# A change to a kernel

A Trainium2 kernel in Tile. Each change is traced through the code before it is run; then its result is given, and at the end why.

## The inputs

From the reference program:

~~~python
D_MODEL = 2048
BATCH = 1
SEQ = 256
DEPTH = 1
HGRN_WIDTH = D_MODEL // 2
HGRN_HEAD_DIM = 128
HGRN_HEADS = HGRN_WIDTH // HGRN_HEAD_DIM
CHUNK = 64
ATTN_WIDTH = D_MODEL - HGRN_WIDTH
ATTN_HEAD_DIM = 128
ATTN_HEADS = ATTN_WIDTH // ATTN_HEAD_DIM
ATTN_KV_HEADS = 2
KV_WIDTH = ATTN_KV_HEADS * ATTN_HEAD_DIM
WINDOW = 128
ATTN_BLOCK = 128
KEY_SPAN = ATTN_BLOCK + 2 * WINDOW
REL_BUCKETS = 32
REL_MAX_DIST = 128
D_FF = 5632
EPS = 1e-6
NEG_INF = -1e30
IN_SPLITS = (HGRN_WIDTH, HGRN_WIDTH, HGRN_WIDTH, HGRN_WIDTH, HGRN_WIDTH, ATTN_WIDTH, KV_WIDTH, KV_WIDTH)
IN_COLS = sum(IN_SPLITS)
kernel_name = "hymba_hgrn2_swa_macaron_sandwich"
_drawn_inputs = setup_inputs
def setup_inputs(seed: int = 0) -> dict:
    key = jax.random.key(seed)
    ks = jax.random.split(key, 20)
    f32 = jnp.float32
    def w(k, shape, fan_in):
        return jax.random.normal(k, shape, f32) * fan_in ** -0.5
    def gain(k, shape):
        return 1.0 + 0.02 * jax.random.normal(k, shape, f32)
    return {
        "x": jax.random.normal(ks[0], (BATCH, SEQ, D_MODEL), f32),
        "pre_norm_ffn1": gain(ks[1], (DEPTH, D_MODEL)),
        "post_norm_ffn1": gain(ks[2], (DEPTH, D_MODEL)),
        "w_ffn1_gate_up": w(ks[3], (DEPTH, D_MODEL, 2 * D_FF), D_MODEL),
        "w_ffn1_down": w(ks[4], (DEPTH, D_FF, D_MODEL), D_FF),
        "pre_norm_mix": gain(ks[5], (DEPTH, D_MODEL)),
        "post_norm_mix": gain(ks[6], (DEPTH, D_MODEL)),
        "w_mix_in": w(ks[7], (DEPTH, D_MODEL, IN_COLS), D_MODEL),
        "hgrn_lower_bounds_fwd": 0.1 * jax.random.normal(ks[8], (DEPTH + 1, HGRN_WIDTH), f32),
        "hgrn_lower_bounds_bwd": 0.1 * jax.random.normal(ks[9], (DEPTH + 1, HGRN_WIDTH), f32),
        "hgrn_out_norm": gain(ks[10], (DEPTH, HGRN_WIDTH)),
        "attn_sink": 0.5 * jax.random.normal(ks[11], (DEPTH, ATTN_HEADS), f32),
        "w_mix_out": w(ks[12], (DEPTH, HGRN_WIDTH + ATTN_WIDTH, D_MODEL), HGRN_WIDTH + ATTN_WIDTH),
        "pre_norm_ffn2": gain(ks[13], (DEPTH, D_MODEL)),
        "post_norm_ffn2": gain(ks[14], (DEPTH, D_MODEL)),
        "w_ffn2_gate_up": w(ks[15], (DEPTH, D_MODEL, 2 * D_FF), D_MODEL),
        "w_ffn2_down": w(ks[16], (DEPTH, D_FF, D_MODEL), D_FF),
        "rel_bias_table": 0.5 * jax.random.normal(ks[17], (REL_BUCKETS, ATTN_HEADS), f32),
    }
def setup_inputs(seed=0):
    import zlib
    import numpy as np
    out = dict(_drawn_inputs(seed))
    spreads = {}
    factors = {'post_norm_ffn1': 3.557,
     'post_norm_mix': 3.98,
     'hgrn_out_norm': 11.974,
     'attn_sink': 86.2,
     'pre_norm_ffn2': 17.918,
     'post_norm_ffn2': 96.523,
     'rel_bias_table': 2.712}
    for name, (base, spread) in spreads.items():
        noise = np.random.default_rng([zlib.crc32(name.encode()), seed]).standard_normal(out[name].shape)
        drawn = base * np.exp(spread * noise) if base else spread * noise
        out[name] = __import__('jax').numpy.asarray(drawn.astype(out[name].dtype))
    for name, factor in factors.items():
        out[name] = (out[name] * factor).astype(out[name].dtype)
    return out
~~~

## The kernel

This version passes the check below. Parts that the changes do not touch are left out, as marked.

~~~python
import math
from contextlib import ExitStack
import numpy as np
import concourse.bass as bass
import concourse.tile as tile
from concourse import mybir
from concourse.masks import make_identity
from concourse._compat import with_exitstack
F32 = mybir.dt.float32
F32R = mybir.dt.float32r
U8 = mybir.dt.uint8
I32 = mybir.dt.int32
# ... lines 13 to 16 left out
P = 128
D = 2048
T = 256
DFF = 5632
KT = D // P
EPS = 1e-6
# ... lines 23 to 63 left out
):
    nc = tc.nc
    const = ctx.enter_context(tc.tile_pool(name="const", bufs=1))
    xp = ctx.enter_context(tc.tile_pool(name="xp", bufs=1))
    rawp = ctx.enter_context(tc.tile_pool(name="rawp", bufs=3))
    hip = ctx.enter_context(tc.tile_pool(name="hip", bufs=5))
    lop = ctx.enter_context(tc.tile_pool(name="lop", bufs=5))
    psum = ctx.enter_context(tc.tile_pool(name="psum", bufs=4, space=bass.MemoryType.PSUM))
    dram = ctx.enter_context(tc.tile_pool(name="dram", bufs=1, space=bass.MemoryType.DRAM))
    uid = [0]
    def nm(s):
        uid[0] += 1
        return f"{s}_{uid[0]}"
    def pa():
        return psum.tile([P, 512], F32, tag="pa", name=nm("pa"))
    def pb():
# ... lines 80 to 89 stand in the diff
    make_identity(nc, ident)
    ones = const.tile([P, P], F32, tag="ones", name="ones")
    nc.vector.memset(ones, 1.0)
    mhalf = const.tile([P, 4], F32, tag="mhalf", name="mhalf")
    nc.vector.memset(mhalf, -0.5)
    stat = ctx.enter_context(tc.tile_pool(name="stat", bufs=4))
    stat.tile([P, 104], F32, tag="line", name="line", bufs=1)
    idle = stat.tile([P, 512], BF16, tag="jk", name="idle", bufs=1)
    nc.vector.memset(idle, 0.0)
    def busy(n):
        bank = pb()
        for i in range(n):
            nc.tensor.matmul(bank, idle[:, 0:P], idle, start=(i == 0), stop=(i == n - 1))
    xin_cm = tc.tile_pool(name="xin", bufs=1, reuse_waits="tile")
    first_in = xin_cm.__enter__().tile([P, KT + KT * T], F32, tag="xin", name="xin")
    gain1 = first_in[:, 0:KT]
    xin = first_in[:, KT:].rearrange("p (k t) -> p k t", k=KT)
    def load_columns(k, n):
        a, b = (KT if k else 0), KT
        part = slice(a + k * T, b + (k + n) * T)
        nc.sync.dma_start(first_in[:, part], x_columns[:, part])
# ... lines 111 to 113 left out
    load_columns(0, 1)
# ... lines 115 to 117 left out
    rs2, two, rest = (scales[:, 2 * i : 2 * i + 2] for i in range(3))
    ratio = scales[:, 6:7]
    def fetch_tile(raw, src):
        for i in range(2):
            part = slice(i * 1024, (i + 1) * 1024)
            nc.sync.dma_start(raw[:, part], src[:, part])
    def add_second(raw, src):
        nc.gpsimd.dma_start(raw[:, 0:1024], src[:, 512:1536], accum_op=ALU.add)
    def load(src):
        raw = rawp.tile([P, 2048], F32, tag="raw", name=nm("raw"))
        fetch_tile(raw, src)
        return raw
    def split_load(src):
        return split(load(src))
    def split(raw, hp=hip, lp=lop, middle=None):
        hs, ls = [], []
        for i in range(2):
            if i and middle:
                middle()
            h, l = split_half(raw, i, hp, lp)
            hs.append(h)
            ls.append(l)
        return hs, ls
    def split_half(raw, i, hp=hip, lp=lop):
        part = raw[:, i * 1024 : (i + 1) * 1024]
        h = hp.tile([P, 1024], F32R, tag="h", name=nm("h"))
        l = lp.tile([P, 1024], F32R, tag="l", name=nm("l"))
        split_act(h, l, part)
        return h, l
    def split_act(hi, lo, src):
        nc.scalar.copy(hi, src)
        nc.vector.tensor_tensor(lo, src, hi.bitcast(F32), ALU.subtract)
    def rsqrt_of(ssq, scale, eps):
        tot = stat.tile([P, 1], F32, tag="tot", name=nm("tot"))
        nc.vector.tensor_reduce(tot, ssq, axis=AX.X, op=ALU.add)
        v = stat.tile([P, 1], F32, tag="v", name=nm("v"))
        nc.vector.tensor_scalar(v, tot, scale, eps, ALU.mult, ALU.add)
        r = stat.tile([P, 1], F32, tag="r", name=nm("r"))
        nc.gpsimd.tensor_tensor(r, v, mhalf[:, 0:1], ALU.pow)
# ... lines 157 to 168 left out
    def turn(m, q):
        bank = pa() if m == 0 else pb()
        for j in range(4):
            k = q * 4 + j
            nc.tensor.transpose(
                bank[:, j * P : (j + 1) * P], res["X"][:, m, k * P : (k + 1) * P], ident
# ... lines 175 to 177 left out
    def take_views(m, q, gain, xt, bank, js=range(4)):
        for j in js:
# ... lines 180 to 182 left out
            yield src, gain[:, k : k + 1], hi, lo
# ... lines 184 to 186 left out
    def take_lo(*a):
        for src, g, hi, lo in take_views(*a):
            nc.vector.scalar_tensor_tensor(
                lo, src, g, hi.bitcast(F32), ALU.mult, ALU.subtract
# ... lines 191 to 194 left out
    def pre_stats():
        with tc.issue_after(last["act"].ins):
            pre_stats_now()
    squared = {}
    def square_x(m, q):
        if m not in squared:
            squared[m] = (stat.tile([P, 4], F32, tag="ssq", name=nm("ssq")), set())
        ssq, done = squared[m]
        if q not in done:
            done.add(q)
            jk = stat.tile([P, 512], BF16, tag="jk", name=nm("jk"), bufs=1)
            nc.scalar.activation(
                jk, res["X"][:, m, q * 512 : (q + 1) * 512], AF.Square, accum_out=ssq[:, q : q + 1]
            )
    def pre_stats_now():
        for m in range(2):
            for q in range(4):
                square_x(m, q)
            r = rsqrt_of(squared.pop(m)[0], 1.0 / D, EPS)
            last["rs2"] = nc.vector.tensor_copy(rs2[:, m : m + 1], r)
    def power_and_rest():
        for part, a, b in ((two, 0x7F800000, 0), (rest, 0x007FFFFF, 0x3F800000)):
            nc.vector.tensor_scalar(
                part.bitcast(I32), rs2.bitcast(I32), a, b, ALU.bitwise_and, ALU.bitwise_or
            )
        nc.vector.tensor_scalar(
            ratio.bitcast(I32),
            two[:, 0:1].bitcast(I32),
            0x7F800000,
            0x7F800000,
            ALU.bitwise_and,
            ALU.bitwise_xor,
        )
        nc.vector.tensor_scalar(ratio, ratio, two[:, 1:2], 0.5, ALU.mult, ALU.mult)
        nc.vector.tensor_scalar(rest[:, 1:2], rest[:, 1:2], two[:, 0:1], None, ALU.mult)
        nc.vector.tensor_copy(rest[:, 0:1], rs2[:, 0:1])
    def spread_begin(factor, n=2):
        ps = pb()
        for m in range(n):
            nc.vector.tensor_scalar(
                R[:, m * P : (m + 1) * P], ident, factor[:, m : m + 1], None, ALU.mult
            )
        nc.tensor.matmul(ps[:, : n * P], ones, R[:, : n * P], start=True, stop=True)
        return ps[:, : n * P]
    def spread(factor=rs2, n=2):
        nc.vector.tensor_copy(R[:, : n * P], spread_begin(factor, n))
    def xcol(xt, k, part=None):
        t = xt[k // 8][:, k % 8]
        if part is None:
            return t.rearrange("p a t -> p (a t)")
        return t[:, part, :]
    def proj_T_pieces(c0, xt, slot):
        for kh in range(2):
            hs, ls = split_load(mix_tile("T", c0, kh))
# ... lines 249 to 251 left out
            def big(kk, f):
                k = kh * 8 + kk
                nc.tensor.matmul(
                    slot[f], weights(hs, kk, f), xcol(xt, k), start=(k == 0), stop=(k == KT - 1)
                )
            def small(kk, f):
                nc.tensor.matmul(
                    slot[f][:, 0:T],
                    weights(ls, kk, f),
# ... lines 261 to 273 left out
    class LeadN:
        def __init__(self, c0, slot):
            self.c0, self.slot = c0, slot
        def load(self):
            raws = [load(mix_tile("N", self.c0, kc)) for kc in range(2)]
            self.parts = [split(raws[0]), ([], [])]
            self.late = raws[1]
        def more(self, i):
            for part, of in zip(self.parts[1], split_half(self.late, i)):
                part.append(of)
        def pieces(self, m, xt):
            for k in range(8):
                hs, ls = self.parts[k // 4]
                products_N(xt, self.slot, m, k, hs[k % 4 // 2], ls[k % 4 // 2], k % 2 * 512, 512)
                if k % 2:
                    yield
# ... lines 290 to 298 left out
    def proj_N_pieces(c0, xt, slot):
        for kc in range(4):
            hs, ls = split_load(mix_tile("N", c0, kc))
            for m in range(2):
                for kk in range(4):
                    i = kk // 2
                    products_N(xt, slot, m, kc * 4 + kk, hs[i], ls[i], kk % 2 * 512, 512)
# ... lines 306 to 314 left out
    class Blocks:
        ahead = None
        rooms = 4
        def __init__(self, tiles, sums):
            self.tiles, self.sums = tiles, sums
        def begin(self, order, c=None):
            self.order, self.pos, self.seen = order, 0, {}
            self.c = c or [[pa(), pa()], [pb(), pb()]]
            self.p = None
            self.mixed = {u for u in order if u in self.sums}
            at = [i for i, u in enumerate(order) if u in self.mixed]
            some = len(at)
            plain = len(order) - some
# ... lines 328 to 330 left out
            self.of = {}
            for i in range(4):
                self.of["p", i] = 3 * some
                self.of["c", i // 2, i % 2] = 6 * plain + (3 * some if i < 3 else 0)
        def bank(self, at):
            return self.p[at[1]] if at[0] == "p" else self.c[at[1]][at[2]]
        def three(self, at, ah, al, h, l):
            for lhs, rhs in ((ah, h), (ah, l), (al, h)):
                n = self.seen.get(at, 0) + 1
                self.seen[at] = n
                ends = self.of[at] - (self.rest if at[0] == "c" else 0)
                nc.tensor.matmul(
# ... lines 343 to 346 left out
                    stop=n in (ends, self.of[at]),
                    skip_group_check=n > ends,
                )
        def plain(self, u, hs, ls, m, n, k):
            a = self.tiles[u]
            ms = slice(m * P, (m + 1) * P)
            o = (n ^ k) * 512
            cs = slice(o, o + 512)
            self.three(("c", m, n), a[:, k, 0, ms], a[:, k, 1, ms], hs[k][:, cs], ls[k][:, cs])
        def loaded(self, u):
            return load(self.source(u))
        def one_block(self):
            return (
                p.tile([P, 1024], F32R, tag=t, name=nm(t))[:, 0:512]
                for p, t in ((hip, "h"), (lop, "l"))
            )
        def products(self, u, first, lower, upper, last, order=range(7)):
            if not self.p:
                self.p = [pa(), pa(), pb(), pb()]
# ... lines 366 to 411 left out
        def begin_next(self):
            if len(self.ahead) == 1:
                self.ahead.append(self.loaded(self.ahead[0]))
            else:
                self.ahead += split_half(self.ahead[1], 0)
        def work(self, upto, among=None):
            while self.pos < upto:
                u = self.order[self.pos]
                if u in self.mixed:
                    v = self.order[self.pos + 1]
                    if v not in self.mixed and self.pos + 1 < upto:
# ... lines 423 to 426 left out
                else:
                    if self.ahead:
                        _, raw, h, l = self.ahead
                        self.ahead = None
                        hs, ls = zip((h, l), split_half(raw, 1))
                    else:
                        hs, ls = split(self.loaded(u))
                    self.play(u, hs, ls, among)
                self.pos += 1
        def play(self, u, hs, ls, among=None):
            if self.pos == self.after + 1 and not self.within:
# ... lines 438 to 440 left out
            if self.pos in (self.after, self.after + 1):
                places.sort(key=lambda at: at[1:])
            fold = self.fold() if self.within and self.pos == self.after else None
            for i, (k, m, n) in enumerate(places):
# ... lines 445 to 448 left out
                self.plain(u, hs, ls, m, n, k)
# ... lines 450 to 452 left out
    class Pairs(Blocks):
# ... lines 454 to 456 left out
        def __init__(self, w, orders, tiles, sums, room, gain_src, keep=(), near=()):
            super().__init__(tiles, sums)
# ... lines 459 to 461 left out
            self.ssq = [
                stat.tile([P, 4], F32, tag="ssqr", name=nm("ssqr"), bufs=2) for _ in range(2)
# ... lines 464 to 470 left out
        def source(self, u):
            return Pairs.part(self.w, u, self.now)
        @staticmethod
        def part(w, u, now):
# ... lines 475 to 479 left out
        def left_sums(self, u):
# ... lines 481 to 490 left out
            split_act(w[:, :, 0, :], w[:, :, 1, :], self.sums[u])
# ... lines 492 to 499 left out
        def half_gain(self, pool):
            pg = pool.tile([P, 1024], F32, tag="pg", name=nm("pg"), bufs=1)
            cs = slice(self.now * 1024, (self.now + 1) * 1024)
            nc.sync.dma_start(pg, self.gain_src[0:1, cs].broadcast_to([P, 1024]))
# ... lines 504 to 521 left out
        def squares(self, m, n):
            jk = stat.tile([P, 512], BF16, tag="jk", name=nm("jk"), bufs=1)
            q = 2 * self.now + n
            nc.scalar.activation(
                jk, self.c[m][n], AF.Square, accum_out=self.ssq[m][:, q : q + 1]
            )
        def gains(self, m, n, dst=None):
            if dst is None:
                dst = self.y[m, 2 * self.now + n]
            nc.vector.tensor_tensor(
                dst, self.c[m][n], self.pg[:, n * 512 : (n + 1) * 512], ALU.mult
# ... lines 533 to 536 left out
        def second_run(self):
            for m in range(2):
                for n in range(2):
                    self.squares(m, n)
                    self.gains(m, n)
            self.run(1)
        def hold(self, n, raw=None):
            self.held = self.held or []
            order = self.orders[1]
            for _ in range(n):
                u = order[len(order) - self.HELD + len(self.held)]
                raw = raw or load(self.source(u))
                self.held.append((u, *split(raw, hp=self.post, lp=self.post)))
                raw = None
        def fold_after(self, pos):
            self.after = pos
            self.rest = 6 * (len(self.order) - pos - 1)
        def finish(self, mul, post, new_x=None, gain=None, lead=None):
# ... lines 555 to 558 left out
            if self.held is None:
# ... lines 560 to 565 left out
            X = res["X"]
            if lead:
                lead.load()
            r = [None, None]
            y = self.y
            def products(m, n, part):
                for u, k, hs, ls in [
                    (u, k, hs, ls) for u, hs, ls in held for k in range(2)
                ][part]:
                    self.plain(u, hs, ls, m, n, k)
            def squares(m, n):
                self.squares(m, n)
                if n == 1:
                    r[m] = rsqrt_of(self.ssq[m], 1.0 / (D * mul * mul), EPS / (mul * mul))
            gains = self.gains
            def update(m, q):
                sl = slice(q * 512, (q + 1) * 512)
                nc.vector.scalar_tensor_tensor(
                    X[:, m, sl], y[m, q], r[m], X[:, m, sl], ALU.mult, ALU.add
                )
            def most(m):
                part = stat.tile([P, 1], F32, tag="tot", name=nm("most"))
                nc.vector.tensor_reduce(part, self.ssq[m][:, 0:3], axis=AX.X, op=ALU.add)
                v = stat.tile([P, 1], F32, tag="v", name=nm("v"))
                nc.vector.tensor_scalar(
                    v, part, 1.0 / (D * mul * mul), EPS / (mul * mul), ALU.mult, ALU.add
                )
                return v
            def rest_of(m, v):
                squares_only(m, 1)
                nc.vector.scalar_tensor_tensor(
                    v, self.ssq[m][:, 3:4], 1.0 / (D * mul * mul), v, ALU.mult, ALU.add
                )
                r[m] = stat.tile([P, 1], F32, tag="r", name=nm("r"))
                nc.gpsimd.tensor_tensor(r[m], v, mhalf[:, 0:1], ALU.pow)
            squares_only = self.squares
            def update_aside(m, q):
                sl = slice(q * 512, (q + 1) * 512)
                nc.scalar.mul(y[m, q], y[m, q], r[m])
                nc.gpsimd.tensor_tensor(X[:, m, sl], X[:, m, sl], y[m, q], ALU.add)
            ordered = {mybir.EngineType.PE, mybir.EngineType.DVE, mybir.EngineType.Activation}
            every = slice(None)
            if gain is None:
                def store(m, q):
                    sl = slice(q * 512, (q + 1) * 512)
                    nc.sync.dma_start(out[0, m * P : (m + 1) * P, sl], X[:, m, sl])
# ... lines 612 to 614 left out
                def last_part(q, a, b):
                    at = slice(q * 512 + a, q * 512 + b)
                    nc.vector.scalar_tensor_tensor(
                        X[:, 1, at], y[1, q][:, a:b], r[1], X[:, 1, at], ALU.mult, ALU.add
                    )
                    nc.sync.dma_start(out[0, P : 2 * P, at], X[:, 1, at])
                with tc.manual_schedule(engines=ordered):
                    products(0, 0, every)
                    squares(0, 0)
                    gains(0, 0)
                    products(0, 1, every)
                    squares(0, 1)
                    gains(0, 1)
                    products(1, 0, every)
                    squares(1, 0)
# ... lines 630 to 641 left out
                    nc.scalar.dma_start(out[0, P : 2 * P, 0:512], X[:, 1, 0:512])
# ... lines 643 to 649 left out
            def hi(m, q):
                take_hi(m, q, gain, xt, banks[m, q])
            def lo(m, q, js=range(4)):
                take_lo(m, q, gain, xt, banks[m, q], js)
            with tc.manual_schedule(engines=ordered):
                products(0, 0, every)
                squares(0, 0)
                gains(0, 0)
                lead.more(0)
                products(0, 1, every)
                squares(0, 1)
                lead.more(1)
# ... lines 662 to 665 left out
                squares(1, 0)
                gains(1, 0)
                products(1, 1, slice(0, 3))
                turned(0, 0)
                hi(0, 0)
                products(1, 1, slice(3, None))
                lo(0, 0, (0, 1))
                turned(0, 1)
                squares(1, 1)
                hi(0, 1)
                square_x(0, 0)
                square_x(0, 1)
# ... lines 678 to 684 left out
                first, second = lead.pieces(0, xt), lead.pieces(1, xt)
# ... lines 686 to 693 left out
                square_x(1, 0)
                square_x(1, 1)
# ... lines 696 to 707 left out
    def post_pool():
        return tc.tile_pool(name=nm("post"), bufs=4, reuse_waits="tile")
# ... lines 710 to 725 left out
    def even_half(x):
        x = x.rearrange("p k i t -> p (k i) t")[:, :, P:T]
        return nc.vector.tensor_tensor(
            x, x.bitcast(F32), R[:, None, 0:P].to_broadcast([P, 4, P]), ALU.mult
        )
    class Gated(Blocks):
# ... lines 732 to 740 left out
        def source(self, u, g=None):
            g = self.g if g is None else g
            return self.w[g, u]
        def left_sums(self, u):
            return self.sums[u]
        def plan(self):
            self.here = {g: MIXED_IN if g > 1 else MIXED_IN[:3] for g in range(1, NG)}
            for u in self.here[1]:
                self.sums.setdefault(u, None)
# ... lines 750 to 755 left out
            self.raws, self.firsts, self.split_of = {}, {}, {}
            self.lasting = []
            for pool, n in ((rawp, 3), (self.room, 2)):
                for _ in range(n):
                    raw = pool.tile([P, 2048], F32, tag="raw", name=nm("raw"), bufs=n)
                    if pool is rawp:
                        self.lasting.append(raw)
                    self.load_next(raw)
        def load_next(self, raw):
            if self.wanted:
                g, u = self.wanted.pop(0)
                fetch_tile(raw, self.source(u, g))
                self.raws[g, u] = raw
            elif any(raw is one for one in self.lasting):
                self.next_stage(raw)
        def prepare(self, g, u):
            if u not in self.here.get(g, ()):
                return
            raw = self.raws[g, u]
            h, l = (self.room.tile([P, 512], F32R, tag=t, name=nm(t), bufs=3) for t in ("h1", "l1"))
            split_act(h, l, raw[:, 0:512])
            add_second(raw, self.source(u, g))
            self.firsts[g, u] = h, l
        def splits(self, g, u):
            raw = self.raws[g, u]
            got = self.split_of[g, u] = []
            if (g, u) in self.firsts:
                b11, b12, b22, b21 = (raw[:, i * 512 : (i + 1) * 512] for i in range(4))
                got.append(split_half(raw, 1))
# ... lines 785 to 787 left out
                got.append(split_half(raw, 0))
                yield
                got.append(split_half(raw, 1))
                self.load_next(raw)
            else:
                got.append(split_half(raw, 0))
                yield
                got.append(split_half(raw, 1))
                self.load_next(raw)
            yield
        def take(self, g, u):
            got = self.split_of.pop((g, u))
            del self.raws[g, u]
# ... lines 801 to 805 left out
            hs, ls = zip(*got)
            return [
                (lambda k=k, m=m, n=n: self.plain(u, hs, ls, m, n, k))
# ... lines 809 to 815 left out
        def load(self):
            raws = [load(self.source(u)) for u in range(2)]
            self.parts = [split(raws[0]), ([], [])]
            self.late = raws[1]
        def more(self, i):
            for part, of in zip(self.parts[1], split_half(self.late, i)):
                part.append(of)
        def piece(self, u, k, m):
            for n in range(2):
                self.plain(u, *self.parts[u], m, n, k)
        def pieces(self, m, xt):
            self.see(xt)
            for u in range(2):
                for k in range(2):
# ... lines 830 to 836 stand in the diff
            early_cm = tc.tile_pool(name=nm("he"), bufs=NU - LATE - AWAY, reuse_waits="tile")
            early = early_cm.__enter__()
            room_cm = tc.tile_pool(name=nm("gx"), bufs=1, reuse_waits="tile")
            gated.room = room_cm.__enter__()
            hts, sums, away = [], {}, {}
            where_X_was = []
            def room_for(tag):
                return work.tile([P, 512], F32, tag=tag, name=nm(tag))
            def sums_room(u):
                n = MIXED.index(u)
                if n == 0:
                    where_X_was.append(xp.tile([P, 8, 4, P], F32, tag="X", name=nm("sums")))
                return where_X_was[0][:, n]
# ... lines 850 to 863 left out
            def sums_in(u):
# ... lines 865 to 872 left out
                split_act(w[:, :, 0, :], w[:, :, 1, :], ws)
                gated.sums[u] = w
# ... lines 875 to 880 left out
            def units(c, scale):
# ... lines 882 to 886 left out
                def times(m):
                    z = zs[m]
                    nc.vector.scalar_tensor_tensor(
                        z, c[m][1], scale[:, m : m + 1], z, ALU.mult, ALU.mult
# ... lines 891 to 900 left out
                for j in range(2):
                    bank = (pa, pb)[j]()
# ... lines 903 to 911 left out
                for bank in banks:
                    g = len(hts)
                    u = bank.rearrange("p (k t) -> p k t", k=2)
                    if g in MIXED_EARLY:
                        u = room_for("z").rearrange("p (k t) -> p k t", k=2)
                        nc.scalar.copy(u.rearrange("p k t -> p (k t)"), bank)
                    pool = early if AWAY <= g < NU - LATE else late
                    ht = pool.tile([P, 2, 2, T], F32R, tag="ht", name=nm("ht"))
                    split_act(ht[:, :, 0, :], ht[:, :, 1, :], u)
                    hts.append(ht)
                    if g in MIXED_EARLY:
                        sums[g] = sums_of(u, sums_room(g))
                yield
# ... lines 925 to 931 stand in the diff
                if u == 5:
                    gated.work(u + 1, lambda: spread(ratio, 1))
                else:
                    gated.work(u + 1)
                if u == 4:
                    power_and_rest()
                for done in {5: (0, 1, 2, 3, 4), 6: (5, 6), 7: (7,)}.get(u, ()):
                    even(done)
                    if done in MIXED_IN[:2]:
                        sums_in(done)
                if u == 7:
                    sums_in(MIXED_IN[2])
                if u == 5 and aside:
                    aside()
# ... lines 946 to 1009 left out
            coming = [i for _, i in in_order]
            raws, firsts, got = {}, {}, {}
# ... lines 1012 to 1014 left out
            def load_down(raw):
                if coming and (coming[0] < NU + 19 or any(raw is one for one in gated.lasting)):
                    i = coming.pop(0)
                    r, u = steps[i]
                    fetch_tile(raw, Pairs.part(w_dn, u, r))
                    raws[i] = raw
# ... lines 1021 to 1023 left out
            def first_block(i):
                firsts[i] = tuple(rows.one_block())
                split_act(*firsts[i], blocks(raws[i])[0])
            def prepare(i):
                if i < len(steps) and steps[i][1] in added[steps[i][0]]:
                    r, u = steps[i]
                    first_block(i)
                    add_second(raws[i], Pairs.part(w_dn, u, r))
            def splits(i):
# ... lines 1033 to 1035 left out
                raw = raws[i]
                parts = got[i] = []
                b11, b12, b22, b21 = blocks(raw)
                if not as_seven(r, u):
                    parts.append(split_half(raw, 0))
                    yield
                    parts.append(split_half(raw, 1))
# ... lines 1043 to 1053 left out
                parts.append(split_half(raw, 1))
# ... lines 1055 to 1058 left out
                parts.append(split_half(raw, 0))
                yield
                parts.append(split_half(raw, 1))
                load_down(raw)
                yield
            def products(i, among=None):
                r, u = steps[i]
                rows.pos = i - r * NU
                del raws[i]
                if as_seven(r, u):
                    rows.products(u, firsts.pop(i), *got.pop(i))
                else:
                    rows.play(u, *zip(*got.pop(i)), among)
                rows.pos += 1
            waiting = units(gated.c, rs2)
            some(waiting, 2)
            with tc.manual_schedule():
# ... lines 1076 to 1096 left out
                for u in (*MIXED[8:], 17):
                    sums[u] = None
                rows = Pairs(w_dn, orders, hts, sums, work, post_gain, near=MIXED[:2])
# ... lines 1100 to 1105 left out
                    load_down(back.tile([P, 2048], F32, tag="raw", name=nm("raw"), bufs=2))
# ... lines 1107 to 1112 left out
                for i in range(2, 2 * NU - Pairs.HELD):
# ... lines 1114 to 1123 left out
                    if i == NU + 18:
                        rows.hold(1, raws[2 * NU - 2])
# ... lines 1126 to 1128 left out
                    if i in again_at:
                        sums[again_at[i]] = sums_again(again_at[i])
                    if i == 8:
                        rows.half_gain(far["pool"])
                    if i == NU - 1:
                        sums[19] = None
# ... lines 1135 to 1138 left out
                rows.hold(1, raws[2 * NU - 1])
                for _ in fold:
                    pass
            return rows.finish(
                mul=0.5, post=post, new_x=again, gain=gain, lead=lead
            )
    def two_banks():
        return [[pa(), pa()], [pb(), pb()]]
    gated = Gated(w_ffn1_gate_up, two_banks())
    xt = new_xt()
    gated.see(xt)
    with tc.manual_schedule():
        def taken(ks):
            for k in ks:
                hi, lo = (xt[k // 8][:, k % 8, i] for i in range(2))
                g = gain1[:, k : k + 1]
                last["act"] = nc.scalar.mul(hi, xin[:, k], g)
                nc.vector.scalar_tensor_tensor(
                    lo, xin[:, k], g, hi.bitcast(F32), ALU.mult, ALU.subtract
                )
        raw = rawp.tile([P, 2048], F32, tag="raw", name=nm("raw"))
        first = gated.source(0)
        def arrive(i, eng=nc.sync):
            part = slice(i * 512, (i + 1) * 512)
            eng.dma_start(raw[:, part], first[:, part])
        h, l = (
            p.tile([P, 1024], F32R, tag=t, name=nm(t)) for p, t in ((hip, "h"), (lop, "l"))
        )
# ... lines 1167 to 1220 stand in the diff
        nc.gpsimd.dma_start(cols, vectors)
        tab = stat.tile([REL_BUCKETS, HEADS], F32, tag="tab", name="tab", bufs=1)
        nc.gpsimd.dma_start(tab, rel_bias_table)
        rows = rawp.tile([P, 2048], F32, tag="raw", name="bias_rows")
        oh = rows[0:REL_BUCKETS, 0:REL_W]
        ng = rows[0:HEADS, REL_W : 2 * REL_W]
        vec = rows[0:HEADS, 2 * REL_W : 3 * REL_W]
        nc.gpsimd.dma_start(oh, onehot)
        nc.gpsimd.dma_start(ng, negwin)
        bps = pb()
        nc.tensor.matmul(bps[0:HEADS, :], tab, oh, start=True, stop=True)
        nc.vector.tensor_tensor(vec, bps[0:HEADS, :], ng, ALU.add)
        row = dram.tile([HEADS, REL_W], F32, tag="row", name="row")
        nc.gpsimd.dma_start(row, vec)
        later["flat"] = row.rearrange("a r -> (a r)")
    def again_from(src):
        def again():
            res["X"] = new_X()
            for m in range(2):
                nc.sync.dma_start(res["X"][:, m, :], src[m * P : (m + 1) * P, :])
        return again
    kvbanks = [pa(), pa()]
    xt = ffn(
        gated,
        w_ffn1_down,
        post_norm_ffn1,
        again_from(x[0]),
# ... lines 1248 to 1253 stand in the diff
        nc.sync.dma_start(between[m * P : (m + 1) * P, :], res["X"][:, m, :])
    with ExitStack() as s2:
        keepy = s2.enter_context(tc.tile_pool(name="keepy", bufs=1, reuse_waits="tile"))
        mid_cm = tc.tile_pool(name="mid", bufs=1, reuse_waits="tile")
        mid = mid_cm.__enter__()
        scanm = mid.tile([P, 512], BF16, tag="scanm", name="scanm")
        nc.gpsimd.memset(scanm, 1.0)
        sv = scanm.rearrange("p (n c) -> p n c", c=P)
        nc.gpsimd.memset(sv[:, :, 0:1], 0.0)
        trif = mid.tile([P, 512], F32, tag="q", name="trif")
        nc.sync.dma_start(trif, trimask)
        tri = mid.tile([P, 512], U8, tag="tri", name="tri")
# ... lines 1266 to 1277 left out
        def lower_bounds():
            nc.vector.tensor_tensor(e1, e0, e1, ALU.add)
            nc.vector.reciprocal(e1, e1)
            nc.vector.tensor_tensor(lb, e0, e1, ALU.mult)
            nc.vector.tensor_scalar(oml, lb, -1.0, 1.0, ALU.mult, ALU.add)
# ... lines 1283 to 1287 left out
        room = xp.tile([P, 2, 2048], F32, tag="X", name=nm("vr"))
        token_sums = {}
        class Columns(Blocks):
            def __init__(self, name, order, sevens):
# ... lines 1292 to 1295 left out
                self.firsts, self.raws = {}, {}
            def start(self):
                self.begin(self.columns)
            def source(self, u):
                return mix_tile(self.name, u)
            def left_sums(self, u):
                return token_sums[u]
            def fetch(self, u):
                i = self.sevens.index(u)
                if i < 2:
                    self.raws[u] = room[:, i, 0:1024], room[:, i, 1024:2048]
                else:
                    self.raws[u] = tuple(
                        mid.tile([P, 1024], F32, tag=t, name=nm("vr")) for t in ("sc", "g")
                    )
                for i, half in enumerate(self.raws[u]):
                    nc.sync.dma_start(half, self.source(u)[:, i * 1024 : (i + 1) * 1024])
            def prepare(self, u):
                top, _ = self.raws[u]
# ... lines 1315 to 1322 left out
                split_act(*self.firsts[u], top[:, 0:512])
                add_second(top, self.source(u))
            def seven(self, u, aside=None):
                top, bottom = self.raws.pop(u)
                b11, b22, b21 = top[:, 0:512], bottom[:, 0:512], bottom[:, 512:1024]
                if aside:
                    aside()
                lower = split_half(bottom, 0)
                nc.vector.tensor_tensor(b22, b11, b22, ALU.add)
                nc.vector.tensor_tensor(b21, b22, b21, ALU.add)
                upper = split_half(top, 0)
                if aside:
                    aside()
                last = split_half(bottom, 0)
# ... lines 1337 to 1346 left out
        def sum_up(u):
# ... lines 1348 to 1354 left out
            split_act(w[:, :, 0, :], w[:, :, 1, :], sums_of(whole, s))
# ... lines 1356 to 1364 left out
        def turned_keys():
            tp = pb()
# ... lines 1367 to 1372 left out
        with tc.manual_schedule(engines=ordered):
            late = [load(mix_tile("N", 6144, kc)) for kc in (2, 3)]
            parts = [split(late[0]), ([], [])]
            def next_half(i):
                for part, of in zip(parts[1], split_half(late[1], i)):
                    part.append(of)
            def kv(kc, m):
                hs, ls = parts[kc - 2]
                for kk in range(4):
                    products_N(
                        xt, kvbanks, m, kc * 4 + kk, hs[kk // 2], ls[kk // 2], kk % 2 * 512, 512
# ... lines 1384 to 1388 left out
            for m in range(2):
                for q in (2, 3):
                    square_x(m, q)
            rs = [rsqrt_of(squared.pop(m)[0], 1.0 / D, EPS) for m in range(2)]
# ... lines 1393 to 1395 left out
            for m in range(2):
                nc.vector.tensor_copy(rs2[:, m : m + 1], rs[m])
            power_and_rest()
# ... lines 1399 to 1408 left out
            first = [split_half(raw, 0)]
            nc.vector.tensor_copy(R[:, :P], bank)
            even(0)
            first.append(split_half(raw, 1))
# ... lines 1413 to 1417 left out
            for m in range(2):
                by = rs2[:, m : m + 1]
                nc.scalar.mul(kz[:, m, :], kvbanks[m][:, :256], by)
                nc.scalar.mul(va[:, m, :], kvbanks[m][:, 256:], by)
            values.play(0, *zip(*first))
            values.pos = 1
            values.work(2)
            for m in range(2):
                nc.vector.scalar_tensor_tensor(
                    low[:, 0, m, :],
                    kvbanks[m][:, 256:],
                    rs2[:, m : m + 1],
                    va[:, m, :].bitcast(F32),
                    ALU.mult,
# ... lines 1432 to 1445 left out
            raws = [both.loaded(0)]
            both.fetch(6)
            both.prepare(3)
            raws.append(both.loaded(1))
            both.fetch(5)
            values.work(KT // 2, lambda: first.append(split(raws[0])))
# ... lines 1452 to 1458 left out
            both.pos = 1
            bank = spread_begin(rest)
            tp = turned_keys()
            second = split(raws[1])
            sum_up(5)
            split_act(*(t.rearrange("p j t -> p (j t)") for t in kTs), tp)
            nc.vector.tensor_copy(R, bank)
            both.play(1, *second)
            both.pos = 2
# ... lines 1468 to 1478 left out
            for m in range(2):
                by = rest[:, m : m + 1]
                sl = both.c[m][0]
                nc.scalar.activation(g[:, m, :], sl, AF.Sigmoid, scale=by)
                nc.vector.scalar_tensor_tensor(g[:, m, :], sl, by, g[:, m, :], ALU.mult, ALU.mult)
        turned_z = []
        def turn_z():
            yield 8
            for i, bank in enumerate((pa(), pb())):
# ... lines 1488 to 1496 left out
        def side_step(pieces=1):
            wait[0] -= pieces
            while side and wait[0] <= 0:
                n = next(side[0], None)
                if n is None:
# ... lines 1502 to 1507 left out
        def headpair(c0, tag, dst=None, backwards=False):
            sl = [pa(), pa()]
            for _ in proj_T_pieces(c0, xt, sl):
                side_step()
            z = dst
            if z is None:
                z = mid.tile([P, 2, T], F32, tag=tag, name=nm(tag))
            halves_sum(z, sl)
            if backwards:
                y = mid.tile([P, 2, T], F32, tag="ot", name=nm(tag), bufs=2)
                for j in range(2):
                    nc.vector.tensor_tensor(
# ... lines 1520 to 1522 left out
                        ALU.mult,
# ... lines 1524 to 1526 left out
                split_act(h, l, y)
                return h, l
            nc.vector.tensor_tensor(z, z, bcR(), ALU.mult)
# ... lines 1530 to 1537 left out
        wide = xp.tile([P, 2, 1024], F32, tag="X", name=nm("wide"))
        k = wide[:, 0].rearrange("p (d j t) -> p d j t", d=2, t=T)
        dm = wide[:, 1].rearrange("p (d c) -> p d c", d=2)
        def gate_sums(hp, z, src):
            for d in range(2):
                for j in range(2):
                    i = d * 8 + hp * 2 + j
                    nc.vector.tensor_scalar(
# ... lines 1546 to 1549 left out
                        ALU.mult,
# ... lines 1551 to 1553 left out
            nc.vector.tensor_scalar(wide[:, 0], flat, -1.0, 1.0, ALU.mult, ALU.add)
            nc.scalar.activation(flat, flat, AF.Ln)
            cums = []
            for d in range(2):
# ... lines 1558 to 1560 left out
                of = zd if d == 0 else zd[:, ::-1]
                nc.vector.tensor_tensor_scan(to, scanm, of, 0.0, ALU.mult, ALU.add)
# ... lines 1563 to 1572 left out
        def decayed(cums, q):
# ... lines 1574 to 1579 left out
            for d, cum in enumerate(cums):
                nc.vector.tensor_tensor(qd[:, d], flat, qd[:, d], ALU.mult)
                nc.vector.tensor_tensor(
                    kd[:, d], wide[:, 0, d * 512 : (d + 1) * 512], kd[:, d], ALU.mult
# ... lines 1584 to 1597 left out
                nc.vector.tensor_tensor(
                    kx, k[:, d, :, k_from * P : (k_from + 1) * P], kx, ALU.mult
                )
                nc.vector.tensor_tensor(qx, q[:, :, q_to * P : (q_to + 1) * P], qx, ALU.mult)
                ways.append((qd[:, d], kd[:, d], kx, qx))
            return ways
        def hgrn_heads(hp, fw, bw, on):
            ats = []
            scx, scds = pb(), [pb(), pb()]
            for j in range(2):
                base = j * T
                for b in range(2):
                    for d, (qd, kd, kx, qx) in enumerate((fw, bw)):
                        blk = slice(base + b * P, base + (b + 1) * P)
# ... lines 1612 to 1633 left out
            ops = pb()
# ... lines 1635 to 1646 left out
            nc.scalar.activation(on, o4, AF.Square)
            ssq = stat.tile([P, 4], F32, tag="ssq", name=nm("ssqo"))
            nc.vector.tensor_reduce(
                ssq, on.rearrange("p j m v -> p (j m) v"), axis=AX.X, op=ALU.add
            )
            nc.vector.tensor_scalar(ssq, ssq, 1.0 / HD, EPS, ALU.mult, ALU.add)
            rr = stat.tile([P, 4], F32, tag="rr", name=nm("rr"))
            nc.gpsimd.tensor_tensor(rr, ssq, mhalf, ALU.pow)
# ... lines 1655 to 1659 left out
        def gates(half):
            sl = [pa(), pa()]
            for _ in proj_N_pieces(4096 + half * 512, xt, sl):
# ... lines 1663 to 1817 left out
        slots = xp.tile([P, 2, 2048], F32, tag="X", name=nm("slots"))
        raws, first_of = {}, {}
# ... lines 1820 to 1883 left out
        gated = Gated(w_ffn2_gate_up, two_banks())
# ... lines 1885 to 1980 left out
    data = {name: _np.ascontiguousarray(a) for name, a in laid_out.items()}
# ... lines 1982 to 1994 left out
~~~

## The check

Each version is built for the chip and then run in the instruction-level simulator with its race detector on. The run must end, and the outputs must be finite and agree with the reference within bounds. A version can fail by a data race, a semaphore race, a deadlock, NaN or inf, wrong values, a read of memory that it has not written, or a refusal by the build. The simulator fills memory that was never written with NaN and refuses most reads of bytes that still belong to an earlier tile. Tile gives a tile its slot at its first write; tiles of one tag take their slots in the order in which the code first writes them, while other ready work may be reordered; a deadlock over slots is found when the kernel is built. The race detector takes semaphore waits and drains, with what follows from them, as order. Queue order serves between TensorE's matmuls and transposes, except in the row-tile case below; on another engine it does not order a compute instruction's write after an earlier compute instruction's read, whatever the distance. It also counts as data races, when nothing orders them, two engines on one PSUM bank and 32-partition quadrant, reads included; two matmuls from different row tiles of one tiling mode into one bank and quadrant; and two Pool instructions in which different Q7 cores both read or both write the same 16 partitions, the cores being counted from each operand's start partition. A wait on an engine's compute instruction covers its earlier compute instructions. Most reads of SBUF or PSUM bytes last written under another tensor's name are refused, padding included.

## Change 1, to the kernel above

~~~diff
--- before.py
+++ after.py
@@ -80,10 +80,7 @@
         return psum.tile([P, 512], F32, tag="pb", name=nm("pb"))
     def new_X():
         return xp.tile([P, 2, D], F32, tag="X", name=nm("X"))
-    res = {"X": new_X()}
-    def load_x(m, q, n=1):
-        sl = slice(q * 512, (q + n) * 512)
-        nc.sync.dma_start(res["X"][:, m, sl], x[0, m * P : (m + 1) * P, sl])
+    res = {}
     warm = const.tile([P, 4], F32, tag="warm", name="warm")
     nc.vector.memset(warm, 0.0)
     ident = const.tile([P, P], F32, tag="ident", name="ident")
@@ -830,7 +827,7 @@
                     self.piece(u, k, m)
                     yield
             self.pos = 2
-    def ffn(gated, w_dn, post_gain, again, gain=None, lead=None, aside=None):
+    def ffn(gated, w_dn, post_gain, again, gain=None, lead=None, aside=None, stats=pre_stats):
         with ExitStack() as st:
             work = st.enter_context(tc.tile_pool(name=nm("wk"), bufs=1, reuse_waits="tile"))
             late = st.enter_context(tc.tile_pool(name=nm("hl"), bufs=LATE, reuse_waits="tile"))
@@ -925,7 +922,7 @@
             def some(steps, n):
                 for _ in range(n):
                     next(steps)
-            pre_stats()
+            stats()
             nc.scalar.activation(warm[:, 0:2], rs2, AF.Silu)
             last = KT // 2 - 1
             for u in range(gated.pos, KT // 2):
@@ -1167,54 +1164,125 @@
         def half(i):
             cs = slice(i * 512, (i + 1) * 512)
             split_act(h[:, cs], l[:, cs], raw[:, cs])
-        def piece(m, n):
-            gated.plain(0, [h], [l], m, n, 0)
+        def coming(u, a=0, b=2):
+            if a == 0:
+                raws[u] = rawp.tile([P, 2048], F32, tag="raw", name=nm("raw"))
+            for i in range(a, b):
+                part = slice(i * 1024, (i + 1) * 1024)
+                nc.sync.dma_start(raws[u][:, part], gated.source(u)[:, part])
+        def parts(u, i, n=2):
+            if i == 0:
+                gated.parts[u] = ([], [])
+            h, l = (
+                p.tile([P, 1024], F32R, tag=t, name=nm(t)) for p, t in ((hip, "h"), (lop, "l"))
+            )
+            w = 1024 // n
+            for j in range(n):
+                split_act(
+                    h[:, j * w : (j + 1) * w],
+                    l[:, j * w : (j + 1) * w],
+                    raws[u][:, i * 1024 + j * w : i * 1024 + (j + 1) * w],
+                )
+            for part, of in zip(gated.parts[u], (h, l)):
+                part.append(of)
+        def pieces(u, k, n=None):
+            for m in range(2):
+                if n is None:
+                    gated.piece(u, k, m)
+                else:
+                    gated.plain(u, *gated.parts[u], m, n, k)
+        def squares(i):
+            part = xin[:, 4 * i : 4 * i + 4].rearrange("p k t -> p (k t)")
+            nc.scalar.activation(part, part, AF.Square)
+        def add_up(a, n):
+            of = [xin[:, i : i + n].rearrange("p k t -> p (k t)") for i in (a, a + n)]
+            nc.vector.tensor_tensor(*of[:1], *of, ALU.add)
         nc.scalar.activation(warm, warm, AF.Silu)
         arrive(0)
         arrive(1)
         load_columns(1, 1)
         arrive(2)
         arrive(3)
-        raws = [load(gated.source(1))]
-        load_columns(2, 2)
-        raws.append(load(gated.source(2)))
-        load_columns(4, 4)
-        raws.append(load(gated.source(3)))
-        load_x(0, 0, 4)
-        load_columns(8, 8)
-        load_x(1, 0, 4)
-        def pieces(u):
-            for k in range(2):
-                for m in range(2):
-                    gated.piece(u, k, m)
+        raws = {0: raw}
+        load_columns(2, 1)
+        coming(1, 0, 1)
+        load_columns(3, 1)
+        coming(1, 1, 2)
+        load_columns(4, 2)
+        coming(2)
+        load_columns(6, 2)
         taken([0])
         half(0)
-        piece(0, 0)
-        piece(1, 0)
+        gated.parts = {0: ([h], [l])}
+        pieces(0, 0, 0)
         half(1)
-        piece(0, 1)
-        piece(1, 1)
+        pieces(0, 0, 1)
         taken([1])
-        hs, ls = zip((h, l), split_half(raw, 1))
-        gated.parts = {0: (hs, ls)}
-        gated.piece(0, 1, 0)
-        gated.piece(0, 1, 1)
-        taken([2, 3])
-        gated.parts[1] = split(raws[0])
-        pieces(1)
-        taken([4, 5])
-        gated.parts[2] = split(raws[1])
-        pieces(2)
-        taken([6, 7])
-        gated.parts[3] = split(raws[2])
-        pieces(3)
-        for q in range(2):
-            square_x(0, q)
-        taken(range(8, 12))
-        for q in range(2, 4):
-            square_x(0, q)
-        taken(range(12, 16))
-        gated.pos = 4
+        parts_0 = gated.parts[0]
+        for part in parts_0:
+            part[:] = part[:1]
+        h1, l1 = (
+            p.tile([P, 1024], F32R, tag=t, name=nm(t)) for p, t in ((hip, "h"), (lop, "l"))
+        )
+        for j in range(2):
+            cs = slice(j * 512, (j + 1) * 512)
+            split_act(h1[:, cs], l1[:, cs], raw[:, 1024 + j * 512 : 1536 + j * 512])
+        for part, of in zip(parts_0, (h1, l1)):
+            part.append(of)
+        coming(3)
+        load_columns(8, 4)
+        pieces(0, 1, 1)
+        pieces(0, 1, 0)
+        taken([2])
+        parts(1, 0)
+        pieces(1, 0, 0)
+        pieces(1, 0, 1)
+        taken([3])
+        parts(1, 1)
+        coming(4)
+        load_columns(12, 4)
+        pieces(1, 1)
+        taken([4])
+        parts(2, 0, 1)
+        pieces(2, 0)
+        taken([5])
+        parts(2, 1, 1)
+        pieces(2, 1)
+        squares(0)
+        taken([6])
+        parts(3, 0, 1)
+        taken([7])
+        pieces(3, 0)
+        parts(3, 1, 1)
+        squares(1)
+        taken([8, 9])
+        pieces(3, 1)
+        add_up(0, 4)
+        taken([10, 11])
+        parts(4, 0, 1)
+        squares(2)
+        pieces(4, 0)
+        taken([12, 13])
+        parts(4, 1, 1)
+        taken([14, 15])
+        add_up(0, 2)
+        pieces(4, 1)
+        squares(3)
+        add_up(8, 4)
+        add_up(8, 2)
+        add_up(0, 1)
+        add_up(8, 1)
+        total = xin[:, 0]
+        nc.vector.tensor_tensor(total, total, xin[:, 8], ALU.add)
+        sums = pb()
+        for m in range(2):
+            nc.tensor.matmul(
+                sums[:, m : m + 1], total[:, m * P : (m + 1) * P], ones[:, 0:1], start=True, stop=True
+            )
+        mean = stat.tile([P, 2], F32, tag="v", name=nm("mean"))
+        nc.vector.tensor_scalar(mean, sums[:, 0:2], 1.0 / D, EPS, ALU.mult, ALU.add)
+        nc.gpsimd.tensor_tensor(rs2, mean, mhalf[:, 0:2], ALU.pow)
+        gated.pos = 5
     xin_cm.__exit__(None, None, None)
     later = {}
     def spread_bias():
@@ -1248,6 +1316,7 @@
         gain=gain2,
         lead=LeadN(6144, kvbanks),
         aside=spread_bias,
+        stats=lambda: None,
     )
     between = dram.tile([T, D], F32, tag="between", name="between")
     for m in range(2):
~~~

### Trace

1. The hunks, in order:
- `res = {}`: the early `X` tile (tag X, pool xp, bufs=1) and `load_x` go.
- `ffn(..., stats=pre_stats)`: new argument; `stats()` replaces `pre_stats()`.
- First projection: `coming`, `parts`, `pieces`, `squares`, `add_up` are added. They touch raw (3 slots), h and l (5 each), xin in place, one `pb` bank, tag v as [P, 2], and `rs2`. `gated.pos` goes from 4 to 5.
- First `ffn` call: `stats=lambda: None`.

2. Does anything read `res["X"]` before it exists? Its readers are `square_x`, `turn` and `X = res["X"]` in `finish`. `square_x` was reached early through `pre_stats` and the removed direct calls; both are gone for the first call. `again_from(...)` executes `res["X"] = new_X()` and is passed as `new_x=again`. The line of `finish` that calls it is left out, but it has to precede `X = res["X"]` as it did before. `squared` now starts empty, and it was emptied by `squared.pop(m)` before, so the later state is equal. The default `stats=pre_stats` is bound after `def pre_stats`, so the second call keeps its statistics.

3. Column loads. `load_columns(0,1)` covers 0:272, that is the gains and k=0. Then come 1; 2; 3; 4-5; 6-7; 8-11; 12-15. Every k in 0..15 is loaded once. `taken` runs 0, 1, 2, 3, 4, 5, 6, 7, 8-9, 10-11, 12-13, 14-15, each after its load in the code. Closed.

4. Raw slots. Slot order is raw0, raw1, raw2, raw3, raw4 over 3 slots. raw3 takes raw0's slot; raw0's last reads are the two `split_act(h1..., raw[:, 1024 + ...])`, before `coming(3)`. raw4 takes raw1's; its last read is in `parts(1, 1)`, before `coming(4)`. `coming(1, 1, 2)` allocates nothing because `a` is 1, and fills the second 1024 columns. No cycle arises.

5. h/l slots, five each: h, h1, (1,0), (1,1), (2,0), then (2,1) on h, (3,0) on h1, (3,1) on (1,0), (4,0) on (1,1), (4,1) on (2,0). Before `parts(2, 1, 1)` the products of h are `pieces(0,0,0)` and `pieces(0,0,1)`, both already traced. The last, (4,1), follows `pieces(2, 0)`. Every release is earlier in program order.

6. Indices of the products. `plain` uses `o = (n ^ k) * 512`. k=0, n=0 reads 0:512, written by `half(0)`; k=0, n=1 reads 512:1024, written by `half(1)`. k=1 uses `hs[1]`, appended to `parts_0` before `pieces(0, 1, 1)`. `part[:] = part[:1]` changes nothing, since each list has one element. For u=4, `parts(4,0,1)` writes the whole tile from raw columns 0:1024, and (4,1) from 1024:2048. Each u in 0..4 gets all eight (k, m, n) combinations, so the group count for five units is complete and position 5 is the right next product.

7. In-place squares. Can `squares(i)` destroy xin values that are still needed? `squares(0)` covers 0..3 after `taken([5])`; `squares(1)` 4..7 after `taken([7])`; `squares(2)` 8..11 after `taken([10, 11])`; `squares(3)` 12..15 after `taken([14, 15])`. ScalarE overwrites what VectorE read for `lo`, and that write-after-read is an ordinary dependency on a tile. Gains in columns 0:16 are outside `xin`.

8. The tree: `add_up(0,4)` gives 0..3 += 4..7; `add_up(0,2)` gives 0..1 += 2..3; `add_up(8,4)` comes after `squares(3)`; then (8,2), (0,1), (8,1), and total = 0 + 8. All 16 blocks are in once. The operands are SBUF fp32 with equal shapes and equal start partitions.

9. The sum over partitions: `total[:, m*P:(m+1)*P]` is 128x128, `ones[:, 0:1]` is 128x1, output [128, 1] in column m. The second start clears bits in the same bank; the Trainium skill's PSUM page says that `first_mm` clears bits and not data, so column 0 stays. `sums` is a third live `pb` beside two of `gated.c`, within 4. VectorE reads it from PSUM; Pool reads `mean` and `mhalf` in SBUF and writes `rs2`. So `rs2[:, m]` is (sum/D + EPS)^-0.5 for token m*128+p, the same quantity as before. Tag v grows by 4 bytes a slot at most before padding.

10. Which consumers of the statistics depend on where the `ffn` loop begins? The loop is `for u in range(gated.pos, KT // 2)` with KT // 2 = 8. Before the change: u = 4, 5, 6, 7. After it, `gated.pos = 5` gives u = 5, 6, 7. Its body has:
`if u == 4: power_and_rest()`.
That branch is no longer taken in the first call. In the second call the printed `pieces` ends at `self.pos = 2`, so u=4 can still occur there.

11. Who else writes `two`, `rest` and `ratio`? They are slices of `scales`: 2:4, 4:6 and column 6. The printed writes are all inside `power_and_rest`. Its other printed call follows `rs = [rsqrt_of(...)...]` in the mixer, after the first `ffn` has ended. The new statistics block writes only `rs2`, columns 0:2; `stats` is `lambda: None`; `spread_bias` touches none of them.

12. First reader: the first trip is u=5, which runs `gated.work(6, lambda: spread(ratio, 1))`. `spread_begin` executes `tensor_scalar(R[:, 0:P], ident, factor[:, 0:1], None, ALU.mult)` with factor = `ratio`. Column 6 of `scales` has no printed writer before this. `spread` then puts the result through the ones matmul into `R`, and `even(0)` to `even(4)` use it. The lines allocating `scales` are left out. Without a fill there, this is a read of never-written memory; with a fill, the ratio would still not be the power-of-two ratio, and values would be wrong.

13. Weighing: slots, banks, squares and the sum close. The skipped `power_and_rest()` is certain on every schedule, and its first effect is the VectorE read of `ratio` at u=5, in the first feed-forward. The forecast is a refused read of unwritten bytes; wrong values come second, if an unseen line fills `scales`.

Verdict before the run: it reads memory that it has not written, or goes out of bounds (chance of passing: 3 in 100).

### Result

The version read memory that it had not written, or went out of bounds.

~~~text
RuntimeError: Attempt to read data for sbuf tensor scales_111 (id: 14) accessed memory that's uninitialized
~~~

## Trying a fix

Steps 10 to 12 found this fault. The message's `scales_111` is the tile whose column 6 is `ratio`; with `gated.pos = 5` the `u == 4` call never fills it before `spread(ratio, 1)`. The repair fills the slices right where `rs2` is finished.

~~~diff
--- before.py
+++ after.py
@@ -1283,4 +1283,5 @@
         nc.vector.tensor_scalar(mean, sums[:, 0:2], 1.0 / D, EPS, ALU.mult, ALU.add)
         nc.gpsimd.tensor_tensor(rs2, mean, mhalf[:, 0:2], ALU.pow)
+        power_and_rest()
         gated.pos = 5
     xin_cm.__exit__(None, None, None)
~~~

`power_and_rest()` now writes `two`, `rest` and `ratio` from the finished `rs2`, ahead of the trip u=5. It takes no slot or bank, and its VectorE work waits only for earlier work, the Pool power and its own earlier writes, so no cycle arises. The second feed-forward still passes u=4. The remaining risk is a later fault that the refused read hid, such as a bound on the values or a race in left-out lines. Chance of passing: 88 in 100.

The patched version passed the check.

The run confirms the repair in the simulator; the patched version was not run on a chip. It is a cure: `two`, `rest` and `ratio` are computed from the finished `rs2` before the trip u = 5. It gives up no part of the change and adds no wait beyond those that the data need. That the second feed-forward passes u = 4 rests partly on left-out lines; the printed ones show `self.pos = 2` and the branch kept.

## Why change 1 failed

The deciding rule, from the stated check, is that most reads of bytes nobody wrote are refused, VectorE's read of `ratio` here among them; a slice of a tile counts as written only where an instruction filled it, so writing `rs2` does nothing for its neighbours. In the passing kernel `gated.pos = 4` made the trip u = 4, which filled the other slices before trip 5.

A chip would be harmed as well (not run): the code would multiply `ident` by whatever bytes `scales` held and spread that factor over half the tokens through `R`.

The trace in hindsight. The forecast before the first run was right. Steps 10 to 12 decided it, and the patched version bears them out by adding only the missing call. Step 2 is false where it says "Its readers are `square_x`, `turn` and `X = res["X"]`": the `dma_start` into `between` also reads `res["X"]`, after the first `ffn`, so nothing follows from it. Step 2 also rested on an unprinted line of `finish`, and step 12 left open whether `scales` is filled; the message settles that it was not. The pass also settles the doubts over slots, in-place squares and the sum over partitions, for the simulator.

To carry over. When a change moves the start or the end of a loop, list every branch or lookup in its body that depends on the index, such as `if u == ...`, and check that each skipped branch's writes are still made before their first reader.
